# A change to a kernel

A Trainium2 kernel in raw Bass. Each change is traced through the code before it is run; then its result is given, and at the end why.

## The inputs

From the reference program:

~~~python
D_MODEL = 1024
BATCH = 1
SEQ = 128
DEPTH = 2
DEC_BATCH = 1
DEC_SEQ = 256
PAST_LEN = 128
GRID_W = 64
HEAD_DIM = 64
MIX_WIDTH = D_MODEL
GROUP_WIDTH = MIX_WIDTH // 4
ATTN_HEADS = GROUP_WIDTH // HEAD_DIM
ATTN_KV_HEADS = ATTN_HEADS // 2
ATTN_GROUP = ATTN_HEADS // ATTN_KV_HEADS
NA_HEADS = GROUP_WIDTH // HEAD_DIM
NA_KH = 8
NA_KW = 16
FOURIER_HEADS = 4
FOURIER_HEAD_W = GROUP_WIDTH // FOURIER_HEADS
POOL_WINDOWS = (2, 4, 8, 16)
POOL_GROUP_W = GROUP_WIDTH // len(POOL_WINDOWS)
Q_BLOCK = 128
ROPE_THETA = 10000.0
ATTN_SCALE = HEAD_DIM ** -0.5
PEER_HEADS = 8
PEER_N_KEYS = 128
PEER_N_EXPERTS = PEER_N_KEYS * PEER_N_KEYS
PEER_KEY_DIM = 256
PEER_TOPK = 16
PEER_CHUNK = 128
ALPHA = (2 * DEPTH) ** 0.25
BETA = (8 * DEPTH) ** -0.25
LN_EPS = 1e-6
RMS_EPS = 1e-6
ADA_CHUNKS = 6
A_Q_W = ATTN_HEADS * HEAD_DIM
A_KV_W = ATTN_KV_HEADS * HEAD_DIM
IN_SPLITS = (A_Q_W, A_KV_W, A_KV_W, GROUP_WIDTH, GROUP_WIDTH, GROUP_WIDTH, GROUP_WIDTH, GROUP_WIDTH)
~~~

The reference program's inputs, by name, type and shape:

~~~text
x_prompt: float32 [1, 128, 1024]
x_sample: float32 [1, 256, 1024]
cache_attn_k: float32 [1, 2, 128, 2, 64]
cache_attn_v: float32 [1, 2, 128, 2, 64]
cache_na_k: float32 [1, 2, 128, 4, 64]
cache_na_v: float32 [1, 2, 128, 4, 64]
c: float32 [1, 1024]
c_ctx: float32 [1024]
w_ada: float32 [2, 1024, 6144]
b_ada: float32 [2, 6144]
w_in: float32 [2, 1024, 1792]
q_norm_g: float32 [2, 64]
k_norm_g: float32 [2, 64]
w_fourier: float32 [2, 256, 256]
na_bias: float32 [2, 4, 15, 31]
w_pool: float32 [2, 4, 64, 64]
pool_scale: float32 [2, 256]
w_out: float32 [2, 1024, 1024]
ln1_g: float32 [2, 1024]
ln1_b: float32 [2, 1024]
ln2_g: float32 [2, 1024]
ln2_b: float32 [2, 1024]
peer_wq: float32 [2, 1024, 2048]
peer_k1: float32 [2, 128, 128]
peer_k2: float32 [2, 128, 128]
peer_u: float32 [2, 16384, 1024]
peer_v: float32 [2, 16384, 1024]
~~~

## The kernel

This version passes the check below. Parts that the changes do not touch are left out, as marked.

~~~python
from contextlib import ExitStack
import concourse.bass as bass
from concourse import mybir
F32 = mybir.dt.float32
U32 = mybir.dt.uint32
ALU = mybir.AluOpType
ACT = mybir.ActivationFunctionType
AX_X = mybir.AxisListType.X
P = 128
D = 1024
KC = D // P
DEPTH = 2
HD = 64
GRID_W = 64
NA_KH = 8
NA_KW = 16
NB = 3
T = NB * P
KEYS = 3 * P
HEADS = 8
TOPK = 16
PICKS = HEADS * TOPK
N_KEYS = 128
EXPERTS = N_KEYS * N_KEYS
ALPHA = (2 * DEPTH) ** 0.25
EPS = 1e-6
WT = 256
RING = 3
DEEP, SHALLOW = 7, 28
SLOTS = 7
BEHIND = 6
COLS = 4
GROUP = 4
DIAGS = 8
LOW = -3.0e38
ADA_T, IN_T, OUT_T, Q_T = 24, 7, 4, 8
BIASES, SMALLS, CACHES = 2, 13, 4
TABLES = [1, 2]
PARTS = [(0, 8), (8, 12), (12, 20), (20, 24)]
SH1, SC1, G1, SH2, SC2, G2 = (KC * i for i in range(6))
T_AQ, T_AKV, T_FX, T_NQ, T_NK, T_NV, T_PX = range(7)
CHAINS = [[0], [1, 2]]
STAGES = [(l, c) for l in range(DEPTH) for c in range(2)]
TURNS = DEPTH * NB
TOTAL = TURNS * PICKS
BASE = [0, PICKS, 3 * PICKS, 4 * PICKS, 6 * PICKS]
SIDES = 12
DOT_AHEAD = 6
WEIGHT_AHEAD = 2
START = [-1000, BASE[0], BASE[1] + 134, BASE[2] + 5]
PITCH = [2, 2, 3, 2]
def ada_at(l, i):
    if l == 0 and i >= PARTS[3][0]:
        return START[0] + 59 + i - PARTS[3][0]
    if l == 0:
        return START[0] - 40 + 5 * i if i < PARTS[0][1] else START[0] + 6 + 3 * (i - PARTS[0][1])
    return BASE[1] + 6 + 5 * i
def col_count(l, i):
    return l * (ADA_T + 1) + i + 1 + (i >= PARTS[0][1])
class Plan:
    def __init__(self, s):
        self.l, self.c = STAGES[s]
        self.bs = CHAINS[self.c]
        self.nb = len(self.bs)
        self.pitch = PITCH[s]
        self.jobs = [(b, m, h) for b in self.bs for m in range(2) for h in range(4)]
        self.units = 5 * self.nb + 4
        self.lo, self.hi = self.bs[0] * P, (self.bs[-1] + 1) * P
        self.width = self.nb * P
        self.norm = START[s] - (24 if s == 0 else 0)
        self.modulate = START[s] + 3
        self.proj = START[s] + 2 * self.nb + 2
        self.qk = self.proj + self.pitch * 2 * self.nb + 1
        self.gate = self.proj + self.pitch * self.units
        self.att = self.gate + 4 + 2 * self.nb
        self.att_len = max(self.pitch * len(self.jobs) + 6, 2 * SIDES)
        self.out = self.att + self.att_len
        self.out_pitch = 1 if self.c else self.pitch
        self.post = self.out + self.out_pitch * OUT_T * self.nb
        self.query = self.post + 3 * (self.nb - 1) + 6
    def unit(self, j, i):
        return sum(2 if t in (T_NQ, T_NK) else self.nb for t in range(j)) + i
PLANS = [Plan(s) for s in range(len(STAGES))]
def late_at(s, h):
    if s == 0:
        return BASE[s] + max(-9, 16 * h - 32)
    return max(PLANS[s].query + 8, BASE[s] + 16 * h - 32)
def projs_before(s):
    return sum(PLANS[i].units + SIDES for i in range(s))
def outs_before(s):
    return sum(OUT_T * PLANS[i].nb for i in range(s))
LN_LOADS = [(-1000, 0, 1, [0, 1]),
            (PLANS[1].post + 6, 0, 2, [("y", 0), ("y", 1)]),
            (2 * PICKS + 7, 1, 1, [2]),
            (PLANS[2].post + 3, 0, 2, [("y", 2)]),
            (3 * PICKS + 7, 1, 1, [3]),
            (PLANS[3].post + 6, 1, 2, [("y", 3), ("y", 4), ("y", 5)])]
LN_LAST = [e[3][-1] for e in LN_LOADS[:-1]]
def turn_of(l, b):
    return l * NB + b
def stream(b):
    return 0 if b == 0 else 1
def tile_at(tile):
    kind, s, j = tile
    if kind == "ada":
        return ada_at(s, j), 0
    p = PLANS[s]
    if kind == "table":
        return p.att + j, -1
    return (p.proj + p.pitch * p.unit(j, 0) if kind == "in" else p.out + p.out_pitch * p.nb * j), 1
TILES = sorted([("ada", l, j) for l in range(DEPTH) for j in range(ADA_T)]
               + [(kind, s, j) for s in range(len(STAGES)) for kind, n in (("in", IN_T), ("table", 3 if STAGES[s][1] else 1), ("out", OUT_T))
                  for j in range(n)],
               key=tile_at)
def slot_of(n):
    return n % DEEP if n < SHALLOW else (n - SHALLOW) % RING
def tile_before(n):
    return n - DEEP if n < SHALLOW + RING else n - RING
def parts_of(tile):
    kind, s, j = tile
    return {0: 2, 1: 1, 2: 16}[2 * j if STAGES[s][1] == 0 else j or 1] if kind == "table" else 1
def landings(n):
    return sum(parts_of(TILES[m]) for m in range(n + 1) if slot_of(m) == slot_of(n))
WIDE = BASE[3]
WIDER = SLOTS + RING
def row_slot(n):
    if n < WIDE:
        return n % SLOTS
    k = (n - WIDE) % WIDER
    return (WIDE + k) % SLOTS if k < SLOTS else k
def row_before(n):
    if n < WIDE + SLOTS:
        return n - SLOTS
    return n - WIDER if n >= WIDE + WIDER else -1
def row_landings(n):
    i = row_slot(n)
    narrow = (min(n, WIDE - 1) - i) // SLOTS + 1 if i < SLOTS else 0
    return narrow + ((n - WIDE) // WIDER + 1 if n >= WIDE else 0)
class Steps:
    def __init__(self, eng):
        self.eng, self.taken, self.given = eng, {}, {}
    def take(self, sem, n=1, unit=1):
        k = self.taken[sem.name] = self.taken.get(sem.name, 0) + n
        self.eng.wait_ge(sem, k * unit)
    def free(self, sem, depth):
        k = self.taken[sem.name] = self.taken.get(sem.name, 0) + 1
        if k > depth:
            self.eng.wait_ge(sem, k - depth)
    def give(self, ins, sem):
        self.given[sem.name] = self.given.get(sem.name, 0) + 1
        ins.then_inc(sem, 1)
    def step(self, ins, sem):
        self.give(ins, sem)
        self.eng.wait_ge(sem, self.given[sem.name])
class Beside:
    def __init__(self, *programs):
        self.programs = [[p, next(p, None)] for p in programs]
    def until(self, t):
        while True:
            due = [e for e in self.programs if e[1] is not None and e[1] <= t]
            if not due:
                return
            first = min(due, key=lambda e: e[1])
            first[1] = next(first[0], None)
def program(nc, ins, outs):
    with ExitStack() as ctx:
        def sb(name, shape, dt=F32):
            return ctx.enter_context(nc.sbuf_tensor(name, shape, dt))
        def sem(name):
            return ctx.enter_context(nc.semaphore(name))
        ps = ctx.enter_context(nc.psum_tensor("ps", [P, 8, 512], F32))
        ps_y = ps[:, 0:2, :].rearrange("p a n -> p (a n)")
        ps_turn = ps[:, 2:4, :].rearrange("p a n -> p (a n)")
        ps_sc = [ps[:, 2 + i, :] for i in range(2)]
        ps_proj = [ps[:, 4 + i, :] for i in range(2)]
        ps_q = ps[:, 6, :]
        ps_pt = ps[:, 7, 0:3 * P]
        ps_o = ps[:, 7, 3 * P:4 * P]
        ps_rows = [[ps[:, i, :] for i in range(2)], ps_proj]
        ps_cols = [ps[:, 6, 0:146], ps[:, 7, 0:146]]
        x = sb("x", [P, NB, D])
        hT = sb("hT", [P, KC, T])
        mixT = hT
        h2 = sb("h2", [P, NB, D])
        xhat = h2
        ring = sb("ring", [P, RING, KC, WT])
        q_tile = sb("q_tile", [P, KC, WT])
        ada_row = sb("ada_row", [P, 2, WT])
        add_groups = sb("add_groups", [P, 2])
        ada_raw = sb("ada_raw", [P, 146])
        p_scale = ada_raw[:, 144:146]
        ada = sb("ada", [P, 6 * KC, 2])
        gate = sb("gate", [P, 2, D])
        ln_g = sb("ln_g", [P, D])
        ln_b = sb("ln_b", [P, D])
# ... lines 196 to 231 left out
        rot = sb("rot", [P, 6, HD])
        mixed = rot[:].rearrange("p h d -> p (h d)")[:, 0:WT]
        nmax = sb("nmax", [P, 2])
        psums = sb("psums", [P, 2])
# ... lines 236 to 308 left out
        mo_ready = sem("mo_ready")
        mo_free = sem("mo_free")
# ... lines 311 to 332 left out
        def place(n):
            i = slot_of(n)
            if i < RING:
                return ring[:, i]
            rows = (u_rows, v_rows)[(i - RING) // 2]
            a = 2 * ((i - RING) % 2)
            return rows[:, a:a + 2, :].rearrange("p a (b n) -> p (a b) n", n=WT)
        def row(rows, n):
            i = row_slot(n)
            if i < SLOTS:
                return rows[:, i, :]
            half = 4 * (rows is v_rows)
            return ring[:, i - SLOTS, half:half + 4, :].rearrange("p k n -> p (k n)")
        block = ctx.enter_context(nc.Block())
        def side_at(s, kind, n):
            b = PLANS[s].bs[0]
            nb = PLANS[s].nb
            flat = h2[:, b:b + nb, :].rearrange("p b d -> p (b d)")
            if kind == "fx":
                return flat[:, n * 2 * P:(n + 1) * 2 * P]
            if kind == "px":
                return flat[:, (nb + n) * 2 * P:(nb + n + 1) * 2 * P]
            return flat[:, nb * 4 * P + n * nb * P:nb * 4 * P + (n + 1) * nb * P]
        def load_small(eng, l):
            def load(dst, src, s):
                eng.dma_start(dst, src).then_inc(s, 16)
# ... lines 359 to 368 left out
        def load_caches(eng, l):
            def load(dst, src):
                eng.dma_start(dst, src).then_inc(cache_in[l], 16)
            load(cache_k[:, 0:P], ins["cache_attn_k"][0, l].rearrange("t h d -> t (h d)"))
            load(cache_k[:, P:3 * P], ins["cache_na_k"][0, l].rearrange("t h d -> t (h d)"))
            load(av[:, 2, :], ins["cache_attn_v"][0, l].rearrange("t h d -> t (h d)"))
            load(nv[:, 2, :], ins["cache_na_v"][0, l].rearrange("t h d -> t (h d)"))
        def prompt_tables(n):
            flat = place(n).rearrange("p k n -> p (k n)")
            return (flat[:, 0:2 * P].rearrange("p (m n) -> p m n", m=2),
                    flat[:, 2 * P:6 * P].rearrange("p (g n) -> p g n", g=4))
# ... lines 380 to 397 left out
        def _(sp):
            for n, (kind, s, j) in enumerate(TILES):
                if tile_before(n) >= 0:
# ... lines 401 to 410 left out
                    else:
                        sp.wait_ge(mo_ready, outs_before(ws) + (wj + 1) * PLANS[ws].nb)
                if kind == "ada" and s == 1 and j == 0:
                    sp.wait_ge(small_used, 1)
# ... lines 415 to 419 left out
                l = s if kind == "ada" else STAGES[s][0]
                sp.dma_start(place(n), w_view[kind][l][:, :, j * WT:(j + 1) * WT]).then_inc(w_landed[slot_of(n)], 16)
        @block.gpsimd
        def _(pool):
# ... lines 424 to 433 left out
            def gather_u(n):
                turn, k = n // PICKS, n % PICKS
                if k % TOPK == 0:
                    pool.wait_ge(idx_ready[turn % 2], turn // 2 * HEADS + k // TOPK + 1)
                if row_before(n) >= 0:
                    pool.wait_ge(u_free, row_before(n) + 1)
                if n == WIDE + SLOTS:
                    pool.wait_ge(mo_ready, outs_before(len(STAGES)))
                nc.gpsimd.indirect_dma_start(row(u_rows, n), None, table_u,
                                             bass.IndirectOffsetOnAxis(idx[:, turn % NB, k:k + 1], 0)).then_inc(u_landed[row_slot(n)], 16)
            def gather_v(n):
                turn, k = n // PICKS, n % PICKS
                if row_before(n) >= 0:
                    pool.wait_ge(v_free, row_before(n) + 1)
                nc.gpsimd.indirect_dma_start(row(v_rows, n), None, table_v,
                                             bass.IndirectOffsetOnAxis(idx[:, turn % NB, k:k + 1], 0)).then_inc(v_landed[row_slot(n)], 16)
# ... lines 450 to 455 left out
        def _(act):
            st = Steps(act)
            def load(dst, src, s):
                act.dma_start(dst, src).then_inc(s, 16)
            def load_ln(l, which):
                load(ln_g[:], ins[f"ln{which}_g"][l:l + 1, :].to_broadcast([P, D]), ln_in)
                load(ln_b[:], ins[f"ln{which}_b"][l:l + 1, :].to_broadcast([P, D]), ln_in)
            def load_q(l, h):
                load(q_tile[:], w_view["q"][l][:, :, h * WT:(h + 1) * WT], q_tile_in)
# ... lines 465 to 486 left out
            def loads():
                yield PLANS[0].proj + 9
                load_ln(0, 1)
                yield PLANS[0].att + 8
                load_q(0, 0)
                yield PLANS[0].out + 2
                load(x[:, 1:3, :], ins["x_sample"][0].rearrange("(b p) d -> p b d", p=P), x_in[1])
            def roots(s):
                T_ = PLANS[s]
                def root(t_, scale=1.0):
                    st.take(var_ready)
                    st.give(nc.scalar.activation(t_, t_, ACT.Sqrt, bias=eps[:], scale=scale), std_ready)
# ... lines 499 to 507 left out
            def roots_y():
                for turn in range(TURNS):
                    yield (turn + 1) * PICKS + 4
                    st.take(var_y_ready)
                    st.give(nc.scalar.activation(rstd_y[:], rstd_y[:], ACT.Sqrt, bias=eps[:]), std_y_ready)
            def gates(s):
                st.take(turn_ready)
                st.step(nc.scalar.copy(gate[:, s, :], ps_turn), turn_free)
                act.sem_inc(gate_ready, 1)
            def modulate(b, sh, sc):
                st.take(turn_ready)
                for k in range(KC):
                    ins_ = nc.scalar.activation(hT[:, k, b * P:(b + 1) * P], ps_turn[:, k * P:(k + 1) * P], ACT.Identity,
                                                bias=ada[:, sh + k, stream(b):stream(b) + 1],
                                                scale=ada[:, sc + k, stream(b):stream(b) + 1])
                st.step(ins_, turn_free)
                act.sem_inc(hT_ready, 1)
            def query(s, h):
                w = PLANS[s].width
                st.take(q_ready)
                st.step(nc.scalar.copy(qT[:, 0:2 * w], ps_q[:, 0:2 * w]), qT_ready)
                if h + 1 < HEADS:
                    load_q(PLANS[s].l, h + 1)
                elif s + 1 < len(STAGES):
                    load_q(PLANS[s + 1].l, 0)
            def weights_exp(b, h):
                st.take(gexp_in)
                st.give(nc.scalar.activation(gw[:, b, h], gw[:, b, h], ACT.Exp), gexp_out)
            def mixer(s):
                T_ = PLANS[s]
                l, c, bs, nb, w = T_.l, T_.c, T_.bs, T_.nb, T_.width
                J = len(T_.jobs)
# ... lines 540 to 545 left out
                def evacuate(*pairs, scale=1.0):
                    st.take(proj_ready)
                    src = ps_proj[st.taken["proj_ready"] % 2 ^ 1]
                    for dst, lo, hi in pairs:
                        part_ = src[:, lo:hi]
                        if len(dst.shape) == 4:
                            part_ = part_.rearrange("p (k g d) -> p k g d", k=2, g=2)
                        ins_ = nc.scalar.activation(dst, part_, ACT.Copy, scale=scale)
                    st.step(ins_, proj_free)
                    act.sem_inc(in_ready, 1)
# ... lines 556 to 571 left out
                if c == 0:
                    act.dma_start(outs[3][0, l].rearrange("t h d -> t (h d)"), av[:, 0, :]).then_inc(out_done, 16)
                    act.dma_start(outs[5][0, l].rearrange("t h d -> t (h d)"), nv[:, 0, :]).then_inc(out_done, 16)
                yield T_.gate + 1
                if l > 0:
                    act.wait_ge(gate_used, c + 1)
                gates(c)
                yield T_.gate + 3
                st.take(turn_ready)
                if c == 0:
# ... lines 582 to 591 left out
                for i in range(nb):
                    yield T_.gate + 5 + 2 * i
                    st.take(turn_ready)
                    nc.scalar.activation(aqT[:, :, i * P:(i + 1) * P], ps_turn[:, 0:2 * P].rearrange("p (c n) -> p c n", c=2),
# ... lines 596 to 598 left out
                def side(n):
                    st.take(proj_ready)
                    src = ps_proj[st.taken["proj_ready"] % 2 ^ 1][:, 0:w]
                    scale = 1.0
                    if n < 4:
# ... lines 604 to 608 left out
                    elif n < 10:
                        dst, scale = mixT[:, 6 + n - 8, T_.lo:T_.hi], p_scale[:, n - 8:n - 7]
                    else:
                        dst = mixT[:, 2 + n - 10, T_.lo:T_.hi]
                    st.step(nc.scalar.activation(dst, src, ACT.Copy, scale=scale), proj_free)
                    act.sem_inc(side_ready, 1)
                def exponent(n):
                    b, m, h = T_.jobs[n]
                    keys = P if c == 0 else KEYS
                    st.take(nmax_ready)
                    if n >= 2:
                        act.wait_ge(pt_ready, jobs_before + n - 1)
                    st.step(nc.scalar.activation(prob[:, n % 2, 0:keys], ps_sc[n % 2][:, 0:keys], ACT.Exp, bias=nmax[:, n % 2:n % 2 + 1],
                                                 accum_out=psums[:, n % 2:n % 2 + 1]), exp_ready)
                def copy_t(n):
                    keys = P if c == 0 else KEYS
                    st.take(pt_ready)
                    if n >= 2:
                        act.wait_ge(o_ready, jobs_before + n - 1)
                    st.step(nc.scalar.copy(probT[:, n % 2, 0:keys], ps_pt[:, 0:keys]), probT_ready)
                def head_out(n):
                    b, m, h = T_.jobs[n]
                    act.wait_ge(o_ready, jobs_before + n + 1)
                    st.step(nc.scalar.copy(mixT[:, (4 if m else 0) + h // 2, b * P:(b + 1) * P], ps_o), o_free)
                for k in range(T_.att_len):
                    yield T_.att + k
# ... lines 635 to 642 left out
                for i, b in enumerate(bs):
                    yield T_.post + 3 * i + 5
                    act.wait_ge(ada_ready, len(PARTS) * l + 3)
                    modulate(b, SH2, SC2)
                    yield T_.post + 3 * i + 7
                    st.take(turn_ready)
                    st.step(nc.scalar.copy(h2[:, b, :], ps_turn), turn_free)
                    act.sem_inc(h2_ready, 1)
                    if i + 1 == nb:
                        if s in (0, 2):
                            pass
                yield T_.query + 2
                query(s, 0)
                yield T_.query + 3
                act.wait_ge(mo_free, outs_before(s + 1))
                gates(c)
                yield T_.query + 9
                weights_exp(bs[0], 0)
            def late(s):
                for h in range(1, HEADS):
                    yield late_at(s, h) + 3
                    query(s, h)
                    yield late_at(s, h) + 10
                    weights_exp(PLANS[s].bs[0], h)
            def second(s):
                yield BASE[s] + 111
                weights_exp(PLANS[s].bs[1], slice(0, HEADS))
            def norms():
                for n, (at_, l, which, users) in enumerate(LN_LOADS[1:]):
                    yield at_
                    act.wait_ge(ln_used, n + 1)
                    load_ln(l, which)
            def sums():
                for turn in range(TURNS - 1):
                    yield (turn + 1) * PICKS
                    act.wait_ge(v_free, (turn + 1) * PICKS)
                    st.step(nc.scalar.copy(product, ps_y), y_free)
                    act.sem_inc(y_copied, 1)
            def results():
                for turn in range(TURNS - NB, TURNS):
                    yield (turn + 1) * PICKS + 8
                    b = turn % NB
                    act.wait_ge(x_ready, turn + 1)
                    dst = outs[0][0] if b == 0 else outs[1][0, (b - 1) * P:b * P, :]
                    act.dma_start(dst, x[:, b, :]).then_inc(stored, 16)
            def weigh(g):
                act.wait_ge(u_free, (g + 1) * GROUP)
                nc.scalar.activation(gelu[:, g % 2, :], dots[:, g % 2, :], ACT.Gelu).then_inc(gelu_ready, 1)
                act.wait_ge(weight_ready, g + 1)
                for m in range(GROUP):
                    n = g * GROUP + m
                    if n >= DIAGS:
                        act.wait_ge(v_free, n - DIAGS + 1)
                    nc.scalar.activation(diag[:, n % DIAGS, :], ident[:], ACT.Copy,
                                         scale=weight[:, g % 2, m:m + 1]).then_inc(diag_ready, 1)
# ... lines 698 to 709 left out
        def _(dve):
            st = Steps(dve)
            V = nc.vector
            def step(ins_):
                st.step(ins_, dve_step)
            def spread(b, stats_, mv_, rstd_, ready):
                for half in range(2):
                    ins_ = V.bn_stats(stats_[:, half, :], x[:, b, half * 512:(half + 1) * 512])
                step(ins_)
                step(V.bn_aggr(mv_, stats_.rearrange("p a b -> p (a b)")))
                st.give(V.tensor_copy(rstd_, mv_[:, 1:2]), ready)
            def normalize(dst, b, mv_, rstd_, ready):
                st.take(ready)
                step(V.reciprocal(rstd_, rstd_))
                return V.tensor_scalar(dst, x[:, b, :], mv_[:, 0:1], rstd_, ALU.subtract, ALU.mult)
            def modulation(l):
                for p, (lo, hi) in enumerate(PARTS):
                    yield ada_at(l, hi - 1) + 5
                    dve.wait_ge(col_copied, len(PARTS) * l + p + 1)
                    step(V.tensor_tensor(ada[:, 2 * lo:2 * hi, :], ada_raw[:, 4 * lo:4 * hi].rearrange("p (c s) -> p c s", s=2),
                                         ada_raw[:, 96 + 2 * lo:96 + 2 * hi].unsqueeze(2).to_broadcast([P, 2 * (hi - lo), 2]), ALU.add))
                    for sc in (SC1, SC2):
                        if 2 * lo <= sc < 2 * hi:
                            step(V.tensor_scalar(ada[:, sc:sc + KC, :], ada[:, sc:sc + KC, :], 1.0, None, ALU.add))
                    dve.sem_inc(ada_ready, 1)
            def pick(l, b, h, last):
                turn = turn_of(l, b)
                step(V.tensor_tensor(cand[:].rearrange("p (i j) -> p i j", i=TOPK),
                                     best[:, b, 0, h].unsqueeze(2).to_broadcast([P, TOPK, TOPK]),
                                     best[:, b, 1, h].unsqueeze(1).to_broadcast([P, TOPK, TOPK]), ALU.add))
                step(V.max(top[:, 0:8], cand[:]))
                V.max_index(pos[:, 0:8], top[:, 0:8], cand[:])
                step(V.match_replace(cand2[:], top[:, 0:8], cand[:], LOW))
                yield
                step(V.max(top[:, 8:16], cand2[:]))
                step(V.max_index(pos[:, 8:16], top[:, 8:16], cand2[:]))
                ins_ = V.tensor_tensor(gw[:, b, h], top[:], top[:, 0:1].to_broadcast([P, TOPK]), ALU.subtract)
                if last:
                    st.give(ins_, gexp_in)
                V.tensor_scalar(pos_ij[:, 0], pos[:], 4, None, ALU.logical_shift_right)
                V.tensor_scalar(pos_ij[:, 1], pos[:], 15, None, ALU.bitwise_and)
                step(V.tensor_copy(best_f[:], best_i[:, b, :, h]))
                step(V.tensor_copy(pos_f[:], pos_ij[:]))
                yield
                full = [P, 2, TOPK, TOPK]
                step(V.tensor_tensor(same[:], pos_f[:].unsqueeze(3).to_broadcast(full),
                                     iota16[:].unsqueeze(1).unsqueeze(1).to_broadcast(full), ALU.is_equal))
                step(V.tensor_tensor(same[:], same[:], best_f[:].unsqueeze(2).to_broadcast(full), ALU.mult))
                step(V.tensor_reduce(found[:], same[:], AX_X, ALU.add))
                step(V.tensor_scalar(idx_f[:], found[:, 0], float(N_KEYS), float(l * EXPERTS), ALU.mult, ALU.add))
                st.step(V.tensor_tensor(idx[:, b, h * TOPK:(h + 1) * TOPK], idx_f[:], found[:, 1], ALU.add), idx_ready[turn % 2])
            def best_eight(s, h):
                st.take(top_ready)
                sides = [(2 * i + half, b, half, ps_q[:, (2 * i + half) * P:(2 * i + half + 1) * P])
                         for i, b in enumerate(PLANS[s].bs) for half in range(2)]
                for i, b, half, scores in sides:
                    ins_ = V.max(best[:, b, half, h, 0:8], scores)
                step(ins_)
                for i, b, half, scores in sides:
                    V.max_index(best_i[:, b, half, h, 0:8], best[:, b, half, h, 0:8], scores)
                    ins_ = V.match_replace(scr[:, i, :], best[:, b, half, h, 0:8], scores, LOW)
                st.step(ins_, top_free)
            def next_eight(s, h):
                sides = [(2 * i + half, b, half) for i, b in enumerate(PLANS[s].bs) for half in range(2)]
                for i, b, half in sides:
                    ins_ = V.max(best[:, b, half, h, 8:16], scr[:, i, :])
                step(ins_)
                for i, b, half in sides:
                    ins_ = V.max_index(best_i[:, b, half, h, 8:16], best[:, b, half, h, 8:16], scr[:, i, :])
                step(ins_)
            def shares(b, h):
                st.take(gexp_out)
                n = h.stop - h.start
                step(V.tensor_reduce(gsum[:, h], gw[:, b, h], AX_X, ALU.add))
                step(V.reciprocal(gsum[:, h], gsum[:, h]))
                step(V.tensor_tensor(gw[:, b, h], gw[:, b, h],
                                     gsum[:, h].unsqueeze(2).to_broadcast([P, n, TOPK]), ALU.mult))
            def mixer(s):
                T_ = PLANS[s]
                l, c, bs, nb, w = T_.l, T_.c, T_.bs, T_.nb, T_.width
                J = len(T_.jobs)
# ... lines 791 to 799 left out
                dve.wait_ge(in_ready, ins_before + T_.unit(T_FX, 0))
                step(V.tensor_tensor(sq[:, 0:nb], qk[:, 0:nb], qk[:, 0:nb], ALU.mult))
                yield T_.qk + 1
                st.give(V.tensor_reduce(ss[:, 0:nb], sq[:, 0:nb], AX_X, ALU.add), var_ready)
                yield T_.qk + 2
                st.take(std_ready)
                step(V.reciprocal(ss[:, 0:nb], ss[:, 0:nb]))
                step(V.tensor_tensor(qk[:, 0:nb], qk[:, 0:nb], ss[:, 0:nb].unsqueeze(3).to_broadcast([P, nb, 6, HD]), ALU.mult))
                yield T_.qk + 3
                if c == 0:
                    dve.wait_ge(small_in[l], 16 * SMALLS)
                ins_ = V.tensor_tensor(qk[:, 0:nb], qk[:, 0:nb], qk_g[:].unsqueeze(1).to_broadcast([P, nb, 6, HD]), ALU.mult)
                if c == 0:
                    st.step(ins_, k_out_ready)
                else:
                    step(ins_)
                    dve.wait_ge(tables_in[1], 16 * TABLES[1])
                    for i in range(nb):
# ... lines 818 to 822 left out
                        for e in range(4):
                            ins_ = V.tensor_tensor(r5[:, :, e, :], s5[:, :, e ^ 1, :],
                                                   sin[:, e, :].unsqueeze(1).to_broadcast([P, 6, 16]), ALU.mult)
                        step(ins_)
                        yield T_.qk + 5 + 2 * i
                        step(V.tensor_tensor(qk[:, i], qk[:, i], cos, ALU.mult))
                        st.step(V.tensor_tensor(qk[:, i], qk[:, i], rot[:], ALU.add), qk_ready)
                def maximum(n):
                    keys = P if c == 0 else KEYS
                    st.take(s_ready)
                    st.step(V.tensor_reduce(nmax[:, n % 2:n % 2 + 1], ps_sc[n % 2][:, 0:keys], AX_X, ALU.max, negate=True), nmax_ready)
                def divide(n):
                    keys = P if c == 0 else KEYS
                    st.take(exp_ready)
                    step(V.reciprocal(psums[:, n % 2:n % 2 + 1], psums[:, n % 2:n % 2 + 1]))
                    st.step(V.tensor_scalar(prob[:, n % 2, 0:keys], prob[:, n % 2, 0:keys], psums[:, n % 2:n % 2 + 1], None,
                                            ALU.mult), prob_ready)
                for k in range(T_.att_len):
                    yield T_.att + k
                    if c == 1 and k in (4, 6):
                        n = TILES.index(("table", s, 2))
                        bias = place(n)[:, 2 * k - 8:2 * k - 4, :]
                        dve.wait_ge(w_landed[slot_of(n)], 16 * landings(n))
                        st.step(V.tensor_tensor(bias, bias, na_mask[:, k // 2 - 2, :].unsqueeze(1).to_broadcast([P, 4, 2 * P]),
                                                ALU.add), bias_ready)
                    if (k - 3) % T_.pitch == 0 and 0 <= (k - 3) // T_.pitch < J:
                        divide((k - 3) // T_.pitch)
                    if (k - 1) % T_.pitch == 0 and 0 <= (k - 1) // T_.pitch < J:
                        maximum((k - 1) // T_.pitch)
                v = 0
                for j in range(OUT_T):
                    for b in bs:
                        yield T_.out + T_.out_pitch * v + 1
                        if v == 0:
                            st.take(gate_ready)
                            if c == 0:
                                dve.wait_ge(k_out_done, 32 * (l + 1))
                        cc = slice(j * WT, (j + 1) * WT)
                        st.take(mo_ready)
                        v += 1
                        st.step(V.tensor_tensor(mixed, ps_sc[st.taken["mo_ready"] % 2 ^ 1][:, 0:WT], gate[:, c, cc], ALU.mult), mo_free)
                        step(V.scalar_tensor_tensor(x[:, b, cc], x[:, b, cc], ALPHA, mixed, ALU.mult, ALU.add))
                for i, b in enumerate(bs):
                    m_, r_ = mv[:, b], rstd[:, b:b + 1]
                    yield T_.post + 3 * i
                    spread(b, stats[:, b], m_, r_, var_ready)
                    yield T_.post + 3 * i + 1
                    if i == 0:
                        dve.wait_ge(ln_in, 32 * (1 + [n for n, e in enumerate(LN_LOADS) if s in e[3]][0]))
                    step(normalize(x[:, b, :], b, m_, r_, std_ready))
                    step(V.tensor_tensor(x[:, b, :], x[:, b, :], ln_g[:], ALU.mult))
                    yield T_.post + 3 * i + 2
                    ins_ = V.tensor_tensor(x[:, b, :], x[:, b, :], ln_b[:], ALU.add)
                    step(ins_)
                    if i + 1 == nb and s in LN_LAST:
                        dve.sem_inc(ln_used, 1)
                    spread(b, stats[:, b], m_, r_, var_ready)
                    yield T_.post + 3 * i + 3
                    st.step(normalize(xhat[:, b, :], b, m_, r_, std_ready), xhat_ready)
                yield T_.query + 4
                best_eight(s, 0)
                yield T_.query + 5
                next_eight(s, 0)
                parts = pick(l, bs[0], 0, True)
                for i in range(3):
                    yield T_.query + 6 + i
                    next(parts, None)
                yield T_.query + 10
                shares(bs[0], slice(0, 1))
                st.take(h2_ready, nb)
                st.take(gate_ready)
            def late(s):
                T_ = PLANS[s]
                for h in range(1, HEADS):
                    at_ = late_at(s, h)
                    yield at_ + 5
                    best_eight(s, h)
                    yield at_ + 6
                    next_eight(s, h)
                    parts = pick(T_.l, T_.bs[0], h, True)
                    for i in range(3):
                        yield at_ + 7 + i
                        next(parts, None)
                    yield at_ + 11
                    shares(T_.bs[0], slice(h, h + 1))
            def second(s):
                T_ = PLANS[s]
                for h in range(HEADS):
                    parts = pick(T_.l, T_.bs[1], h, h == HEADS - 1)
                    for i in range(3):
                        yield BASE[s] + 52 + 8 * h + i
                        next(parts, None)
                yield BASE[s] + 112
                shares(T_.bs[1], slice(0, HEADS))
            def update(turn):
                l, b = turn // NB, turn % NB
                at_ = (turn + 1) * PICKS
                yield at_ + 2
                if turn + 1 < TURNS:
                    dve.wait_ge(y_copied, turn + 1)
                    step(V.tensor_tensor(product, product, gate[:, stream(b), :], ALU.mult))
                else:
                    dve.wait_ge(v_free, at_)
                    step(V.tensor_tensor(product, ps_y, gate[:, stream(b), :], ALU.mult))
                yield at_ + 3
                step(V.scalar_tensor_tensor(x[:, b, :], x[:, b, :], ALPHA, product, ALU.mult, ALU.add))
                if b != 1:
                    dve.sem_inc(gate_used, 1)
                yield at_ + 4
                spread(b, stats_y[:], mv_y[:], rstd_y[:], var_y_ready)
                yield at_ + 5
                dve.wait_ge(ln_in, 32 * (1 + [n for n, e in enumerate(LN_LOADS) if ("y", turn) in e[3]][0]))
                step(normalize(x[:, b, :], b, mv_y[:], rstd_y[:], std_y_ready))
                step(V.tensor_tensor(x[:, b, :], x[:, b, :], ln_g[:], ALU.mult))
                yield at_ + 6
                st.step(V.tensor_tensor(x[:, b, :], x[:, b, :], ln_b[:], ALU.add), x_ready)
                if ("y", turn) in LN_LAST:
                    dve.sem_inc(ln_used, 1)
            def dot(n):
                turn = n // PICKS
                g = n // GROUP
                dve.wait_ge(u_landed[row_slot(n)], 16 * row_landings(n))
                V.tensor_tensor_reduce(out=row(u_rows, n), in0=row(u_rows, n), in1=h2[:, turn % NB, :], scale=1.0,
                                       scalar=0.0, op0=ALU.mult, op1=ALU.add,
                                       accum_out=dots[:, g % 2, n % GROUP:n % GROUP + 1]).then_inc(u_free, 1)
            def weigh(g):
                b = g * GROUP // PICKS % NB
                k = g * GROUP % PICKS
                dve.wait_ge(gelu_ready, g + 1)
                V.tensor_tensor(weight[:, g % 2, :], gelu[:, g % 2, :],
                                gw[:, b].rearrange("p h k -> p (h k)")[:, k:k + GROUP], ALU.mult).then_inc(weight_ready, 1)
            dve.wait_ge(iota_ready, 1)
            dve.wait_ge(consts_in, 16 * 3)
# ... lines 956 to 968 left out
        def _(pe):
            st = Steps(pe)
            M = nc.tensor
            tiles = [0]
            def weights(kind, s, j):
                n = tiles[0]
                tiles[0] += 1
                assert TILES[n] == (kind, s, j)
                pe.wait_ge(w_landed[slot_of(n)], 16 * landings(n))
                return place(n)
            def proj():
                k = st.taken.get("proj_free", 0)
                st.free(proj_free, 2)
                return ps_proj[k % 2]
            def turn_in():
                st.free(turn_free, 1)
            def transposes(b):
                turn_in()
                for k in range(KC):
                    ins_ = M.transpose(ps_turn[:, k * P:(k + 1) * P], xhat[:, b, k * P:(k + 1) * P], ident[:])
                st.give(ins_, turn_ready)
            def gates(g, s):
                turn_in()
                for k in range(KC):
                    ins_ = M.matmul(ps_turn[:, k * P:(k + 1) * P], ada[:, g + k, s:s + 1].to_broadcast([P, P]), ident[:],
                                    start=True, stop=True)
                st.give(ins_, turn_ready)
            def modulation(l):
                def columns(i):
                    pe.wait_ge(row_copied, l * ADA_T + i + 1)
                    for m in range(2):
                        ins_ = M.matmul(ps_cols[l][:, 4 * i + 2 * m:4 * i + 2 * m + 2], ada_row[:, i % 2, m * P:(m + 1) * P], add_groups[:],
                                        start=True, stop=True)
                    ins_.then_inc(col_done, 1)
# ... lines 1003 to 1026 left out
            def query(s, h, half):
                T_ = PLANS[s]
                if half == 0:
                    pe.wait_ge(q_tile_in, 16 * (s * HEADS + h + 1))
                    st.free(top_free, 0) if st.given.get("top_ready", 0) else None
                for k in range(KC):
                    ins_ = M.matmul(ps_q[:, half * T_.width:(half + 1) * T_.width], q_tile[:, k, half * P:(half + 1) * P],
                                    hT[:, k, T_.lo:T_.hi], start=(k == 0), stop=(k == KC - 1))
                if half == 1:
                    st.give(ins_, q_ready)
            def key_scores(s, h):
                T_ = PLANS[s]
                st.take(qT_ready)
                for i in range(T_.nb):
                    for half in range(2):
                        ins_ = M.matmul(ps_q[:, (2 * i + half) * P:(2 * i + half + 1) * P],
                                        qT[:, half * T_.width + i * P:half * T_.width + (i + 1) * P], k12T[:, half, :],
                                        start=True, stop=True)
                st.give(ins_, top_ready)
            def mixer(s):
                T_ = PLANS[s]
                l, c, bs, nb, w = T_.l, T_.c, T_.bs, T_.nb, T_.width
                J = len(T_.jobs)
                jobs_before = sum(len(PLANS[i].jobs) for i in range(s))
                ins_before = sum(PLANS[i].units for i in range(s))
                for i, b in enumerate(bs):
                    yield T_.norm + 2 * i + 2
                    if i == 0:
                        pe.wait_ge(mo_free, outs_before(s)) if s else None
                    st.take(xhat_ready)
                    transposes(b)
# ... lines 1058 to 1106 left out
                def positions(out, lo, src, by):
                    if c == 0:
                        return M.matmul(out[lo:lo + src(0).shape[1], 0:P], src(0), by, start=True, stop=True)
                    for k in range(2):
                        ins_ = M.matmul(out[lo:lo + src(k).shape[1], 0:2 * P], src(k), by[:, k, :], start=(k == 0), stop=(k == 1))
                    return ins_
                tables = []
                def table(kind, i):
                    if c == 0:
                        return tables[0 if kind == "dft" else 1][:, i, :]
                    return tables[0 if kind == "dft" else 1][:, 2 * i:2 * i + 2, :]
                def side(n):
# ... lines 1119 to 1130 left out
                    if n < 4:
                        cc = slice(n // 2 * P, (n // 2 + 1) * P)
                        ins_ = positions(out, 0, lambda k: side_at(s, "fx", k)[:, cc], table("dft", n % 2))
                    elif n < 6:
                        for g in (2 * (n - 4), 2 * (n - 4) + 1):
                            cc = slice(g * HD, (g + 1) * HD)
                            ins_ = positions(out, 64 * (g % 2), lambda k: side_at(s, "px", k)[:, cc], table("pool", g))
                    elif n < 8:
                        for m in range(2):
# ... lines 1140 to 1147 left out
                def scores(n):
# ... lines 1149 to 1156 left out
                    if n >= 2:
                        pe.wait_ge(exp_ready, jobs_before + n - 1)
                    ins_ = M.matmul(ps_sc[n % 2][:, 0:keys_n], q[64 * r:64 * r + 64, cq, i * P:(i + 1) * P],
                                    keys[64 * r:64 * r + 64, 0:keys_n], start=True, stop=True)
                    if m and c:
                        if n == 4:
                            pe.wait_ge(bias_ready, 2 * (l + 1))
                        ins_ = M.matmul(ps_sc[n % 2][:, 0:2 * P], ident[:], place(TILES.index(("table", s, 2)))[:, 4 * i + h, :], start=False, stop=True,
                                        skip_group_check=True)
                    st.give(ins_, s_ready)
                def turn_probs(n):
                    st.take(prob_ready)
                    if n >= 1:
                        pe.wait_ge(probT_ready, jobs_before + n)
                    for k in range(nb + c):
                        ins_ = M.transpose(ps_pt[:, k * P:(k + 1) * P], prob[:, n % 2, k * P:(k + 1) * P], ident[:])
                    st.give(ins_, pt_ready)
                def values(n):
                    b, m, h = T_.jobs[n]
                    st.take(probT_ready)
                    if n % 2 == 0:
                        st.free(o_free, 1)
                    lo = 64 * (h % 2)
                    v = nv[:, :, h * HD:(h + 1) * HD] if m else av[:, :, (h // 2) * HD:(h // 2 + 1) * HD]
                    nk = nb + c
                    for k in range(nk):
                        ins_ = M.matmul(ps_o[lo:lo + 64, :], v[:, k, :], probT[:, n % 2, k * P:(k + 1) * P],
                                        start=(k == 0), stop=(k == nk - 1))
                    st.give(ins_, o_ready)
# ... lines 1186 to 1188 left out
                        values((k - 6) // T_.pitch)
                    if (k - 4) % T_.pitch == 0 and 0 <= (k - 4) // T_.pitch < J:
                        turn_probs((k - 4) // T_.pitch)
                    if k % T_.pitch == 0 and k // T_.pitch < J:
                        scores(k // T_.pitch)
                    if k % 2 == 0 and k // 2 < SIDES:
                        side(k // 2)
                v = 0
                for j in range(OUT_T):
                    for i, b in enumerate(bs):
                        yield T_.out + T_.out_pitch * v
                        if v == 0:
                            pe.wait_ge(o_free, st.given["o_ready"] // 2)
                            pe.wait_ge(side_ready, SIDES * (s + 1))
                        v += 1
                        if i == 0:
                            wt = weights("out", s, j)
                        k_ = st.taken.get("mo_free", 0)
                        st.free(mo_free, 2)
                        for k in range(KC):
                            ins_ = M.matmul(ps_sc[k_ % 2][:, 0:WT], mixT[:, k, b * P:(b + 1) * P], wt[:, k, :],
                                            start=(k == 0), stop=(k == KC - 1))
                        st.give(ins_, mo_ready)
                for i, b in enumerate(bs):
                    yield T_.post + 3 * i + 4
                    if i == 0:
                        pe.wait_ge(mo_free, outs_before(s + 1))
                        if s == 1:
                            pe.wait_ge(mo_ready, outs_before(s + 1))
                            pe.sem_inc(small_used, 1)
                    st.take(xhat_ready)
                    transposes(b)
                    yield T_.post + 3 * i + 6
                    st.take(hT_ready)
                    turn_in()
                    for k in range(KC):
                        ins_ = M.transpose(ps_turn[:, k * P:(k + 1) * P], hT[:, k, b * P:(b + 1) * P], ident[:])
                    st.give(ins_, turn_ready)
                yield T_.query
                pe.wait_ge(col_copied, len(PARTS) * (l + 1))
                query(s, 0, 0)
                yield T_.query + 1
                query(s, 0, 1)
                yield T_.query + 2
                pe.wait_ge(ada_ready, len(PARTS) * l + 4)
                gates(G2, c)
                yield T_.query + 3
                key_scores(s, 0)
            def late(s):
                for h in range(1, HEADS):
                    yield late_at(s, h)
                    query(s, h, 0)
                    yield late_at(s, h) + 2
                    query(s, h, 1)
                    yield late_at(s, h) + 4
                    key_scores(s, h)
            def add(n):
                turn = n // PICKS
                if n == 0:
                    pe.wait_ge(row_copied, ADA_T)
                if n % PICKS == 0 and turn > 0:
                    pe.wait_ge(y_free, turn)
                pe.wait_ge(diag_ready, n + 1)
                pe.wait_ge(v_landed[row_slot(n)], 16 * row_landings(n))
                for half in range(2):
                    ins_ = M.matmul(ps_y[:, half * 512:(half + 1) * 512], diag[:, n % DIAGS, :],
                                    row(v_rows, n)[:, half * 512:(half + 1) * 512], start=(n % PICKS == 0), stop=True,
                                    skip_group_check=True)
                ins_.then_inc(v_free, 1)
            pe.wait_ge(consts_in, 16 * 3)
            turn_in()
            st.give(M.transpose(ps_turn[:, 0:2 * KC], crow, ident[0:2 * KC, 0:2 * KC]), turn_ready)
            pe.wait_ge(silu_ready, 1)
# ... lines 1262 to 1267 left out
_INS = ["x_prompt", "x_sample", "cache_attn_k", "cache_attn_v", "cache_na_k", "cache_na_v", "c", "c_ctx", "w_ada", "b_ada",
        "w_in", "q_norm_g", "k_norm_g", "w_fourier", "w_pool", "pool_scale", "w_out", "ln1_g", "ln1_b",
        "ln2_g", "ln2_b", "peer_wq", "peer_k1", "peer_k2", "peer_u", "peer_v"]
_OUTS = [(1, 128, 1024), (1, 256, 1024), (1, 2, 128, 2, 64), (1, 2, 128, 2, 64), (1, 2, 128, 4, 64), (1, 2, 128, 4, 64)]
def constants():
    import numpy as np
    def dft(n):
        a = 2 * np.pi * (np.outer(np.arange(n), np.arange(n)) % n) / n
        return np.cos(a), np.sin(a)
# ... lines 1277 to 1283 left out
    def pool(n):
        m = np.zeros((4, n, n))
        for g, w in enumerate((2, 4, 8, 16)):
            for t in range(n):
                lo, hi = np.clip([t - w // 2, t - w // 2 + w], 0, n)
                m[g, lo:hi, t] = 1.0 / (hi - lo)
                m[g, t, t] -= 1.0
        return m
# ... lines 1292 to 1307 left out
def slide(table):
    import numpy as np
    off = GRID_W - NA_KW
    wide = np.pad(table, ((0, 0), (0, 0), (0, 0), (off, off)))
    return np.stack([wide[..., GRID_W - 1 - qc:2 * GRID_W - 1 - qc] for qc in range(GRID_W)], axis=2)
def kernel(**inputs):
# ... lines 1314 to 1320 left out
    for name, a in [(n, inputs[n]) for n in _INS] + laid_out + list(constants().items()):
        a = _np.ascontiguousarray(a)
        arrays[f"in_{name}_dram"] = a
        args[name] = nc.dram_tensor(f"in_{name}_dram", a.shape, _mybir.dt.from_np(a.dtype), kind="ExternalInput").ap()
    outs = [nc.dram_tensor(f"out_{i}_dram", shape, _mybir.dt.float32, kind="ExternalOutput").ap()
# ... lines 1326 to 1330 left out
~~~

## The check

Each version is built for the chip and then run in the instruction-level simulator with its race detector on. The run must end, and the outputs must be finite and agree with the reference within bounds. A version can fail by a data race, a semaphore race, a deadlock, NaN or inf, wrong values, a read of memory that it has not written, or a refusal by the build. The simulator fills memory that was never written with NaN and refuses most reads of bytes that still belong to an earlier tile.

## Change 1, to the kernel above

~~~diff
--- before.py
+++ after.py
@@ -76,7 +76,7 @@
         self.att_len = max(self.pitch * len(self.jobs) + 6, 2 * SIDES)
         self.out = self.att + self.att_len
         self.out_pitch = 1 if self.c else self.pitch
-        self.post = self.out + self.out_pitch * OUT_T * self.nb
+        self.post = self.out + self.out_pitch * OUT_T * self.nb + 1
         self.query = self.post + 3 * (self.nb - 1) + 6
     def unit(self, j, i):
         return sum(2 if t in (T_NQ, T_NK) else self.nb for t in range(j)) + i
@@ -172,6 +172,7 @@
         ps_y = ps[:, 0:2, :].rearrange("p a n -> p (a n)")
         ps_turn = ps[:, 2:4, :].rearrange("p a n -> p (a n)")
         ps_sc = [ps[:, 2 + i, :] for i in range(2)]
+        ps_mo = [ps[:, 2 + i % 2, i // 2 * WT:(i // 2 + 1) * WT] for i in range(4)]
         ps_proj = [ps[:, 4 + i, :] for i in range(2)]
         ps_q = ps[:, 6, :]
         ps_pt = ps[:, 7, 0:3 * P]
@@ -660,9 +661,9 @@
                 weights_exp(bs[0], 0)
             def late(s):
                 for h in range(1, HEADS):
-                    yield late_at(s, h) + 3
+                    yield late_at(s, h) + 4
                     query(s, h)
-                    yield late_at(s, h) + 10
+                    yield late_at(s, h) + 14
                     weights_exp(PLANS[s].bs[0], h)
             def second(s):
                 yield BASE[s] + 111
@@ -852,7 +853,7 @@
                 v = 0
                 for j in range(OUT_T):
                     for b in bs:
-                        yield T_.out + T_.out_pitch * v + 1
+                        yield T_.out + T_.out_pitch * v + 2
                         if v == 0:
                             st.take(gate_ready)
                             if c == 0:
@@ -860,7 +861,7 @@
                         cc = slice(j * WT, (j + 1) * WT)
                         st.take(mo_ready)
                         v += 1
-                        st.step(V.tensor_tensor(mixed, ps_sc[st.taken["mo_ready"] % 2 ^ 1][:, 0:WT], gate[:, c, cc], ALU.mult), mo_free)
+                        st.step(V.tensor_tensor(mixed, ps_mo[(st.taken["mo_ready"] - 1) % 4], gate[:, c, cc], ALU.mult), mo_free)
                         step(V.scalar_tensor_tensor(x[:, b, cc], x[:, b, cc], ALPHA, mixed, ALU.mult, ALU.add))
                 for i, b in enumerate(bs):
                     m_, r_ = mv[:, b], rstd[:, b:b + 1]
@@ -895,22 +896,22 @@
                 T_ = PLANS[s]
                 for h in range(1, HEADS):
                     at_ = late_at(s, h)
-                    yield at_ + 5
+                    yield at_ + 8
                     best_eight(s, h)
-                    yield at_ + 6
+                    yield at_ + 9
                     next_eight(s, h)
                     parts = pick(T_.l, T_.bs[0], h, True)
                     for i in range(3):
-                        yield at_ + 7 + i
+                        yield at_ + 10 + i
                         next(parts, None)
-                    yield at_ + 11
+                    yield at_ + 15
                     shares(T_.bs[0], slice(h, h + 1))
             def second(s):
                 T_ = PLANS[s]
                 for h in range(HEADS):
                     parts = pick(T_.l, T_.bs[1], h, h == HEADS - 1)
                     for i in range(3):
-                        yield BASE[s] + 52 + 8 * h + i
+                        yield BASE[s] + 53 + 8 * h + i
                         next(parts, None)
                 yield BASE[s] + 112
                 shares(T_.bs[1], slice(0, HEADS))
@@ -1204,9 +1205,9 @@
                         if i == 0:
                             wt = weights("out", s, j)
                         k_ = st.taken.get("mo_free", 0)
-                        st.free(mo_free, 2)
+                        st.free(mo_free, 4)
                         for k in range(KC):
-                            ins_ = M.matmul(ps_sc[k_ % 2][:, 0:WT], mixT[:, k, b * P:(b + 1) * P], wt[:, k, :],
+                            ins_ = M.matmul(ps_mo[k_ % 4], mixT[:, k, b * P:(b + 1) * P], wt[:, k, :],
                                             start=(k == 0), stop=(k == KC - 1))
                         st.give(ins_, mo_ready)
                 for i, b in enumerate(bs):
@@ -1240,7 +1241,7 @@
                     query(s, h, 0)
                     yield late_at(s, h) + 2
                     query(s, h, 1)
-                    yield late_at(s, h) + 4
+                    yield late_at(s, h) + 6
                     key_scores(s, h)
             def add(n):
                 turn = n // PICKS
~~~

### Trace

1. Hunks in order.
 - `self.post` gains 1, so `query`, the late times and two `LN_LOADS` times derived from it may shift.
 - `ps_mo` names four 256-column areas in PSUM banks 2 and 3.
 - ACT `late`: query copy +3→+4, `weights_exp` +10→+14.
 - DVE out phase: +1→+2, and it reads `ps_mo[(taken-1) % 4]`.
 - DVE `late`: +5..+11 become +8..+15. `second` starts at 53 instead of 52.
 - PE out phase: `free(mo_free, 4)`, writing `ps_mo[k_ % 4]`.
 - PE `late`: `key_scores` +4→+6.

2. Areas. Index 0 is bank 2 columns 0:256, index 1 is bank 3 columns 0:256, index 2 is bank 2 columns 256:512, index 3 is bank 3 columns 256:512. Each is 1 KiB inside one 2 KiB bank, fp32, shape [128, 256], as before. `mixed` is [128, 256]. The operands are legal: TensorE writes PSUM, and VectorE reads one PSUM input.

3. Do producer and consumer name the same area? PE `k_` is the count before `free`: 0, 1, 2, 3, 4. DVE takes first, so it uses 1-1=0, then 1, 2, 3, and the fifth gives 0. Stage totals are 4, 8, 4, 8, so the running count is 4, 12, 16, 24. The fifth PE group waits `mo_free` >= 1, which is area 0's reader. Group 12 (the first of stage 2, count 13) waits 9, the reader of index 8, also area 0. The last (count 24) waits 20, the reader of index 19; 19 % 4 = 3 = 23 % 4. Reuse is covered everywhere.

4. Who held columns 256:512 before the first group? In chain 1 the scores fill 384 columns of `ps_sc`. At v == 0 PE waits `o_free` for every pair of heads. Each `head_out` follows `o_ready`, which follows `probT_ready`, `prob_ready` and `exp_ready`, so the last `maximum` and `exponent` reads are done. At the other end, `pe.wait_ge(mo_free, outs_before(s + 1))` stands before `transposes`. Both ends close over whole banks.

5. Accumulation bits. Group 2 opens with start=True in bank 2, and the zero region is the whole bank. Does it harm group 0? Group 0 ended with k == 7 and PE matmuls complete in order; the Trainium skill's PSUM page says only bits are cleared, not data. Group 1 lies in bank 3. No group is open twice in a bank.

6. Does PE now write bank 2 while DVE reads bank 2? Groups 0 and 2 use disjoint columns, and with depth 4 nothing orders the write of group 2 after the read of group 0. Previously `free(mo_free, 2)` did. The PSUM page calls this same-bank access by two engines a collision even at disjoint columns, so on silicon this is a genuine hazard. By bytes the accesses are disjoint and ordered.

7. Does the printed passing code hold such a pair? `ps_pt` and `ps_o` are both bank 7. After `values(1)`, ACT `head_out(1)` reads `ps_o`. PE's next piece is `turn_probs(2)`, writing `ps_pt`, which waits `prob_ready` for job 2 and `probT_ready` for jobs 0 and 1 but not `o_free`. `free(o_free, 1)` stands only in `values` for even n. So that version leaves an ACT read and a PE write of one bank unordered and is reported clean. That suggests byte-level checking or no overlap in time; it does not prove the new pair safe. This remains the main risk.

8. Plan times. Stage 0: out -948, post -939, query -933. Stage 1: proj 6, gate 34, att 42, out 80, post 89, query 98. Stage 2: att 299, out 329, post 342, query 348. Stage 3: att 431, out 469, post 478, query 487. The last DVE out step at pitch 1 is 80+7+2 = 89 = post, in one generator, so the order holds. At pitch 2 it is -940, below -939; at pitch 3 it is 340, below 342.

9. Out-phase cycles. PE group v of stage 1 is at 80+v and waits DVE work at 80+(v-4)+2 = 78+v, earlier than before relative to PE. DVE at 82+v waits PE at 80+v. No new cycle is visible. SP's `mo_ready` waits keep their counts.

10. Late chain for h at time a: PE a, a+2; ACT copy a+4; PE scores a+6; DVE a+8, a+9, picks a+10..a+12; exp a+14; shares a+15. `gexp_in` is given in the second part, a+11. The order is consistent. `late_at` gives -9 and 0 for stage 0, h = 1, 2: PE at 0 waits `top_free` from DVE at -1, whose earlier work needs no later PE work. Gaps are 16 elsewhere.

11. Can `late` and `second` interleave inside `pick`, which shares `cand`, `top` and `same`? Relative to BASE, late parts are at 16h-22+i, residues 10, 11, 12 mod 16. Second parts are at 53+8h+i, residues 5, 6, 7 and 13, 14, 15. They are disjoint. Without moving `second` to 53, residue 12 would have met. Second's h = 7 gives `gexp_in` at 110, exp 111, shares 112; the late h = 7 shares are at 95, so the single `gexp` counts stay in order.

12. Stage seams. Stage 0's last shares are at 95, stage 1 query at 98. Stage 2's last are at 479, stage 3 query at 487. Stage 3 head 0 shares are at 497; h = 1 starts at 496 but reaches DVE at 504. Head 1 of stage 1 has its idx by 124 and shares at 127, before pick 144.

13. Layer-norm loads at 95, 263, 345, 391 and 484 stay monotone. The stage 1 `ln_used` increment is at DVE 94, stage 2 at 344, stage 3 at 483. Each precedes its load.

14. The definition of `product` is left out. The moved picks (BASE-6 to BASE-4) precede ACT's copy into it at BASE; if it aliased pick buffers the margin would shrink, but no printed line says so. Nothing is rested on that.

15. Weighing. Counts, areas, bank handover and the pick windows close. The riskiest new access is PE writing area 2 while DVE reads area 0; bytes are kept apart by `ps_mo` and reuse by `free(mo_free, 4)`, while bank-level exclusion is lost. The bank 7 precedent makes a report less likely. The forecast is a pass, with a bank conflict as the main alternative.

Verdict before the run: it passes the check (chance of passing: 69 in 100).

### Result

The version failed with a data race.

~~~text
PsumBankConflict: PSUM bank conflict (core 0): DVE READ(ps) and the earlier PE WRITE(ps) both use PSUM bank 2, partitions 0-31, and nothing orders them: the earlier instruction is PE instruction #359 and engine DVE is only synchronized with PE instructions through #349.
Prior Instruction I-15831 :  PE Matmult out=[dt.float32@ps_set+1280:[[4096, 128], [1, 256]]] in=[dt.float32@ring_set+4352:[[6144, 128], [1, 256]], dt.float32@hT_set+384:[[3072, 128], [1, 128]]] start_tensor_calc=False stop_tensor_calc=False tile_size=(128, 128) tile_position=(0, 0) 
Current Instruction I-10274 : DVE TensorTensor wait:S[mo_ready]>=1 out=[dt.float32@rot_set:[[384, 128], [1, 256]]] in=[dt.float32@ps_set+1024:[[4096, 128], [1, 256]], dt.float32@gate_set:[[2048, 128], [1, 256]]] op=AluOpType.mult  update:S[mo_free]++1
~~~

## Trying a fix

Step 6 found it: `ps_set+1280` is `ps_mo[2]`, written by PE #359, and `ps_set+1024` is `ps_mo[0]`, read by DVE, synchronized only through #349, both in bank 2. Four groups in flight need four banks; `ps_proj`'s 4 and 5 are drained by the `side_ready` wait.

~~~diff
--- before.py
+++ after.py
@@ -173,5 +173,5 @@
         ps_turn = ps[:, 2:4, :].rearrange("p a n -> p (a n)")
         ps_sc = [ps[:, 2 + i, :] for i in range(2)]
-        ps_mo = [ps[:, 2 + i % 2, i // 2 * WT:(i // 2 + 1) * WT] for i in range(4)]
+        ps_mo = [ps[:, 2 + i, 0:WT] for i in range(4)]
         ps_proj = [ps[:, 4 + i, :] for i in range(2)]
         ps_q = ps[:, 6, :]
~~~

Each of four areas now owns a bank, and `free(mo_free, 4)` orders its reuse. Banks 4 and 5 are entered after `side_ready` and left through the `mo_free` wait before `transposes`, ahead of the next `proj`; layer 1 rows start at 134, after stage 1's output. The remaining risks are a left-out use of `ps_proj` during output and a later conflict in bank 7. Neither outweighs the closed bounds, so a pass is likely. Chance of passing: 85 in 100.

The patched version passed the check.

The run confirms that the one line clears the conflict within these checks; the patched version was not run on a chip. It cures the fault: depth 4 now meets four banks. Nothing of the change is given up except the packing into banks 2 and 3. That no layer 1 row uses `ps_proj` before 134 was a guess: the row code is left out, and `ada_at` gives only the planned time.

## Why change 1 failed

The rule that decides the case is that two engines may not use one PSUM bank and quadrant unordered, even at different columns; the Trainium skill's PSUM page states it. Before the change, `st.free(mo_free, 2)` on two banks made group 2 wait for group 0's reader. A chip would be harmed if the accesses overlapped: the page reports a collision error and mostly wrong data for colliding reads.

The trace in hindsight. Step 6 named the exact pair and the rule. Of its closing words "disjoint and ordered", "ordered" holds only for reuse of one area: the same step had just said that nothing orders this pair. Step 7 then talked it away: "That suggests byte-level checking or no overlap in time". It assumed that the passing kernel holds an unordered PE write and ACT read in bank 7. The printed code does not establish that, because the ACT attention loop that issues `head_out` is only partly shown; no run shows why that code is clean. A doubtful precedent cannot outweigh a rule that step 6 had itself cited.

Step 15 repeated the error by ranking the lost bank exclusion below a pass. Step 3's "Reuse is covered everywhere" holds for 256-column areas only. At bank level, group 2 (count 3) has no `mo_free` wait at depth 4, while bank 2's reader of group 0 may still be pending. `ps_mo` and `st.free(mo_free, 4)` showed this before the run. The patched version keeps that depth and changes only `ps_mo`. Step 1 miscounts: three `LN_LOADS` times derive from `post`, not two, namely 95, 345 and 484 in step 13's list; the verdict does not turn on it. The stage times of step 8, the residues of step 11 and the `ln_used` order of step 13 hold.

To carry over. When a PSUM ring is deepened by splitting banks into column areas, recount the free depth per bank rather than per area: a PE write and any other engine's access to the same bank in the same 32-partition quadrants need an order between them, whichever comes first. An apparent exception elsewhere in the kernel, resting on partly shown code, does not lift that rule.
